# A change to a kernel

A Trainium2 kernel in raw Bass. Each change is traced through the code before it is run; then its result is given, and at the end why.

## The inputs

From the reference program:

~~~python
D_MODEL = 1024
BATCH = 1
SEQ = 1024
DEPTH = 1
N_MIXERS = 4
EPS = 1e-6
CONV_WIDTH = 31
HGRN_EXPAND = 128
HGRN_HEADS = D_MODEL // HGRN_EXPAND
HGRN_CHUNK = 64
POOL_WINDOWS = (2, 4, 8, 16)
POOL_GROUPS = len(POOL_WINDOWS)
POOL_DIM = D_MODEL // POOL_GROUPS
SB_HEADS = 16
SB_HEAD_DIM = D_MODEL // SB_HEADS
SB_BLOCK = 128
MOE_GROUPS = 4
MOE_EXPERTS_PER_GROUP = 8
MOE_EXPERTS = MOE_GROUPS * MOE_EXPERTS_PER_GROUP
MOE_TOP_K = 2
MOE_HIDDEN = D_MODEL // 2
MOE_BLOCK = 128
ATT_HEADS = 8
ATT_KV_HEADS = 2
ATT_HEAD_DIM = 128
ATT_GROUP = ATT_HEADS // ATT_KV_HEADS
ROPE_THETA = 500000.0
ROPE_FRACTION = 4
IDX_HEADS = 4
IDX_DIM = 64
TOPK_MAX = 256
Q_BLOCK = 128
SSM_EXPAND = 2
SSM_D_INNER = SSM_EXPAND * D_MODEL
SSM_HEAD_DIM = 64
SSM_HEADS = SSM_D_INNER // SSM_HEAD_DIM
SSM_GROUPS = 4
SSM_STATE = 128
SSM_CONV = 4
SSM_CHUNK = 128
N_BRANCHES = 2
ATT_Q_DIM = ATT_HEADS * ATT_HEAD_DIM
ATT_KV_DIM = ATT_KV_HEADS * ATT_HEAD_DIM
IDX_ROT_DIM = IDX_DIM // ROPE_FRACTION
def setup_inputs(seed=0):
    out = dict(first_inputs(seed))
    for name, value in second_inputs(seed + 1).items():
        if name != "x":
            out[name + "_2"] = value
    return out
def setup_inputs(seed=0):
    import zlib
    import numpy as np
    out = dict(_drawn_inputs(seed))
    spreads = {}
    factors = {'ada_b': 2.866,
     'norm_mix_g': 4.386,
     'norm_ffn_g': 2.873,
     'conv_b_in': 8.0,
     'conv_b_dw': 7.505,
     'conv_ln_g': 4.34,
     'conv_ln_b': 8.0,
     'moe_b_rg': 8.0,
     'moe_b_re': 8.0,
     'ada_b_2': 8.0,
     'q_norm_g_2': 8.0,
     'k_norm_g_2': 8.0,
     'idx_k_ln_g_2': 8.0,
     'idx_k_ln_b_2': 154.79,
     'conv_b_2': 8.0,
     'd_skip_2': 5.383,
     'ssm_norm_g_2': 3.398}
    for name, (base, spread) in spreads.items():
        noise = np.random.default_rng([zlib.crc32(name.encode()), seed]).standard_normal(out[name].shape)
        drawn = base * np.exp(spread * noise) if base else spread * noise
        out[name] = jnp.asarray(drawn.astype(out[name].dtype))
    for name, factor in factors.items():
        out[name] = (out[name] * factor).astype(out[name].dtype)
    return out
~~~

## The kernel

This version passes the check below. Parts that the changes do not touch are left out, as marked.

~~~python
import numpy as np
from contextlib import ExitStack
import concourse.bass as bass
from concourse import mybir
F32 = mybir.dt.float32
I32 = mybir.dt.int32
U32 = mybir.dt.uint32
BF16 = mybir.dt.bfloat16
F16 = mybir.dt.float16
ALU = mybir.AluOpType
ACT = mybir.ActivationFunctionType
AX = mybir.AxisListType
P = 128
D = 1024
S = 1024
KC = D // P
TT = S // P
HALF = 512
EPS = 1e-6
CONV = 31
GROUPS, PER_GROUP = 4, 8
EXPERTS = GROUPS * PER_GROUP
FFN = D // 2
SLOT_BLOCKS = 2 * S // P + EXPERTS
HEADS, KV_HEADS, HD = 8, 2, 128
IDX_HEADS, IDX_DIM = 4, 64
TOPK = 256
SSM_INNER, SSM_HEADS, SSM_HD, SSM_GROUPS, SSM_N, SSM_CONV = 2048, 32, 64, 4, 128, 4
HPG = SSM_HEADS // SSM_GROUPS
GW = HPG * SSM_HD
BIG = 1.0e30
W_UP = 256.0
# ... lines 33 to 37 left out
PV_AT, PV_N = {}, 0
# ... lines 39 to 54 left out
def zero_fill(k, eng, zeros, done):
    first, parts = 2 * S // P, 4
    n = (SLOT_BLOCKS - first) // parts
    for i in range(parts):
        a = (first + i * n) * P
        eng.dma_start(k.slot_out[a:a + n * P, :].rearrange("(b p) d -> p b d", p=P),
                      zeros.unsqueeze(1).to_broadcast([P, n, D])).then_inc(done, 16)
    return 16 * parts
class Core:
    def __init__(self, nc, ctx, ins):
        self.nc, self.ctx, self.ins, self.sems = nc, ctx, ins, []
    def sb(self, name, shape, dtype=F32, ctx=None):
        return (ctx or self.ctx).enter_context(self.nc.sbuf_tensor(name, shape, dtype))
    def ps(self, name, shape, dtype=F32, ctx=None):
        return (ctx or self.ctx).enter_context(self.nc.psum_tensor(name, shape, dtype))
    def sem(self, name):
        self.sems.append(self.nc.alloc_semaphore(name))
        return self.sems[-1]
# ... lines 73 to 78 left out
    def pv(self, name, i=0, n=1):
        at = PV_AT[name] + i
        return self.params[:, at:at + n]
def chain(eng, sem):
    count = [0]
    def step(ins):
        count[0] += 1
        ins.then_inc(sem, 1)
        eng.wait_ge(sem, count[0])
    return step
def product(nc, out, lhsT, rhs, start, stop):
    (lh, ll), (rh, rl) = lhsT, rhs
# ... lines 91 to 95 left out
def modulation_stage(k):
# ... lines 97 to 100 left out
    with ExitStack() as ctx:
# ... lines 102 to 108 left out
        dve_step = k.sem("mod_dve_step")
# ... lines 110 to 120 left out
        def _(act):
# ... lines 122 to 126 left out
            nc.scalar.activation(csilu[:, 1, :], k.pv("c_2", 0, KC), ACT.Silu).then_inc(c_ready, 1)
        @block.vector
        def _(dve):
            step = chain(dve, dve_step)
            dve.wait_ge(c_ready, 1)
            for j in range(n1 + n2):
# ... lines 133 to 135 left out
                for c in range(KC):
                    src, scale = ring[:, j % slots, c, :], csilu[:, int(j >= n1), c:c + 1]
# ... lines 138 to 166 left out
def norm_transpose_stage(k, name, src, gain, shift, normed_dram=None, raw_dram=None):
    nc = k.nc
    with ExitStack() as ctx:
# ... lines 170 to 176 left out
        dve_step, stored = k.sem(f"{name}_dve_step"), k.sem(f"{name}_stored")
        block = ctx.enter_context(nc.Block())
        groups = KC * 2
        def at(g):
            return g // 2, slice(g % 2 * HALF, (g % 2 + 1) * HALF)
        @block.scalar
        def _(act):
            for t in range(TT):
                nc.scalar.activation(normed[:, t, :], src[:, t, :], ACT.Square,
                                     accum_out=ss[:, t:t + 1]).then_inc(squared, 1)
            act.wait_ge(var_ready, 1)
            nc.scalar.activation(ss[:, :], ss[:, :], ACT.Sqrt).then_inc(std_ready, 1)
            for g in range(groups):
                act.wait_ge(full_out, g + 1)
                c, span = at(g)
                nc.scalar.copy(k.hT[:, 0, c, span], full[:, g % 4]).then_inc(high_out, 1)
        @block.vector
        def _(dve):
# ... lines 195 to 202 left out
            for g in range(groups):
                dve.wait_ge(transposed, g + 1)
                c, span = at(g)
# ... lines 206 to 211 left out
        def _(pool):
            for g in range(groups):
                c, span = at(g)
# ... lines 215 to 230 left out
        if normed_dram is not None:
            @block.sync
            def _(sp):
                for t in range(TT):
                    sp.wait_ge(normed_ready, t + 1)
                    sp.dma_start(normed_dram[t * P:(t + 1) * P, :], normed[:, t, :]).then_inc(stored, 16)
                sp.wait_ge(stored, 16 * TT)
        if raw_dram is not None:
            @block.sync
            def _(sp):
                sp.dma_start(raw_dram.rearrange("(t p) d -> p t d", p=P), src[:, :, :]).then_inc(stored, 16)
                sp.wait_ge(stored, 16)
def high_part(nc, out, w):
    return nc.scalar.activation(out, w, ACT.Copy, scale=W_UP)
def low_part(nc, out, w, high):
    return nc.vector.scalar_tensor_tensor(out, in0=w, scalar=W_UP, in1=high, op0=ALU.mult, op1=ALU.subtract)
def conv_stage(k):
    nc, ins = k.nc, k.ins
    pad = CONV - 1
    with ExitStack() as ctx:
# ... lines 251 to 254 left out
        sig = k.sb("csig", [P, 2, S], ctx=ctx)
        pool_sum = k.sb("cpool_sum", [P, S], ctx=ctx)
        tap = k.sb("ctap", [P, 2, S], ctx=ctx)
        acc = [[k.ps(f"c{n}{i}", [P, S], ctx=ctx) for i in range(2)] for n in "ag"]
        w_in = [k.sem(f"cw_in{i}") for i in range(2)]
        mm_done, sig_done, u_done, conv_done = k.sem("c_mm"), k.sem("c_sig"), k.sem("c_u"), k.sem("c_conv")
        pads, tap_done, tap_added, dve_step = k.sem("c_pads"), k.sem("c_tap"), k.sem("c_tap_added"), k.sem("c_dve")
# ... lines 262 to 290 left out
        def _(act):
# ... lines 292 to 297 left out
            for i in range(KC):
# ... lines 299 to 303 left out
                nc.scalar.activation(sig[:, i % 2], acc[1][i % 2][:, :], ACT.Sigmoid, scale=1.0 / W_UP,
                                     bias=k.pv("conv_b_in", KC + i)).then_inc(sig_done, 1)
                act.wait_ge(u_done, i + 1)
                for j in range(pool_taps):
# ... lines 308 to 310 left out
                    nc.scalar.activation(tap[:, n % 2], u[:, i % 2, j:j + S], ACT.Copy,
                                         scale=w_down[:, i * CONV + j:i * CONV + j + 1]).then_inc(tap_done, 1)
# ... lines 313 to 328 left out
        def _(dve):
# ... lines 330 to 332 left out
            nc.vector.tensor_scalar(b_up[:, :], k.pv("conv_b_in", 0, KC), W_UP, None, ALU.mult).then_inc(pads, 1)
# ... lines 334 to 342 left out
            for i in range(KC):
# ... lines 344 to 348 left out
                nc.vector.scalar_tensor_tensor(
                    u[:, i % 2, pad:pad + S], in0=acc[0][i % 2][:, :], scalar=b_up[:, i:i + 1],
                    in1=sig[:, i % 2], op0=ALU.add, op1=ALU.mult).then_inc(u_done, 1)
# ... lines 352 to 362 left out
def conv_norm_stage(k):
    nc, ins = k.nc, k.ins
    with ExitStack() as ctx:
# ... lines 366 to 369 left out
        var_sb, std_done, scaled, activated, high, dve_step = (
# ... lines 371 to 408 left out
        def _(act):
# ... lines 410 to 417 left out
            for n, (h, c) in enumerate(pieces):
                act.wait_ge(scaled, n + 1)
                nc.scalar.activation(y(h, c), y(h, c), ACT.Silu, bias=k.pv("conv_ln_b", c),
                                     scale=k.pv("conv_ln_g", c)).then_inc(activated, 1)
# ... lines 422 to 426 left out
def token_projection_stage(k, name, actT, gate_cols, out_dram=None, x_from=None):
    nc, w = k.nc, k.next_w
    with ExitStack() as ctx:
        ws = k.sb(f"{name}_ws", [P, 2, KC, D], F16, ctx=ctx)
        gate = k.sb(f"{name}_gate", [P, D], ctx=ctx)
        gated = k.sb(f"{name}_gated", [P, 2, D], ctx=ctx)
        gate_ps = k.ps(f"{name}_gate_ps", [P, D], ctx=ctx)
        acc = [k.ps(f"{name}_ps{i}", [P, D], ctx=ctx) for i in range(3)]
        gate_mm, gate_sb, high, low = (k.sem(f"{name}_{n}") for n in ("gate_mm", "gate_sb", "high", "low"))
        mm_done, gated_done, added, stored = (k.sem(f"{name}_{n}") for n in ("mm", "gated_done", "added", "stored"))
# ... lines 437 to 439 left out
        def _(sp):
            if x_from is not None:
                sp.dma_start(k.x_tok[:, :, :], x_from.rearrange("(t p) d -> p t d", p=P)).then_inc(x_in, 16)
            if out_dram is not None:
                for t in range(TT):
                    sp.wait_ge(added, t + 1)
                    sp.dma_start(out_dram[t * P:(t + 1) * P, :], k.x_tok[:, t, :]).then_inc(stored, 16)
                sp.wait_ge(stored, 16 * TT)
# ... lines 448 to 473 left out
        def _(act):
# ... lines 475 to 478 left out
            nc.scalar.activation(gate[:, :], gate_ps[:, :], ACT.Copy, scale=1.0 / W_UP).then_inc(gate_sb, 1)
# ... lines 480 to 499 left out
def router_stage(k):
    nc, ins = k.nc, k.ins
    NL = GROUPS + EXPERTS
    with ExitStack() as ctx:
        sb = lambda n, s, d=F32: k.sb(f"r_{n}", s, d, ctx=ctx)
# ... lines 505 to 508 left out
        oh1, oh2, mask = sb("oh1", [P, TT, EXPERTS]), sb("oh2", [P, TT, EXPERTS]), sb("mask", [P, TT, EXPERTS])
        goh, gex = sb("goh", [P, TT, GROUPS]), sb("gex", [P, TT, GROUPS])
        c1, m1, m2, e2, gp = (sb(n, [P, TT]) for n in ("c1", "m1", "m2", "e2", "gp"))
        cnt, nb, cum, start, one = (sb(n, [P, EXPERTS]) for n in ("cnt", "nb", "cum", "start", "one"))
# ... lines 513 to 524 left out
        mask_ready, pos_done, dest_ready, zero_sb, zeroed, scattered, tab_in, tab_done, dve_step = (
# ... lines 526 to 555 left out
                nc.tensor.matmul(pos_ps[:, t, :], lhsT=k.const("before"), rhs=mask[:, t, :],
                                 start=t == 0, stop=True)
# ... lines 558 to 573 left out
        def _(dve):
# ... lines 575 to 608 left out
            v.tensor_tensor(mask[:, :, :], oh1[:, :, :], oh2[:, :, :], ALU.add).then_inc(mask_ready, 1)
# ... lines 610 to 651 left out
def experts_stage(k):
# ... lines 653 to 655 left out
    least = 2 * S // P // 2
    with ExitStack() as ctx:
        sb = lambda n, s, d=F32: k.sb(f"m_{n}", s, d, ctx=ctx)
# ... lines 659 to 667 left out
        g_in, u_in, d_in, x_in, y_stored = (two(n) for n in ("g_in", "u_in", "d_in", "x_in", "y_stored"))
# ... lines 669 to 673 left out
        def count(eng):
            return eng.value_load(k.pairs[0:1, 0:1], min_val=least - 3, max_val=SLOT_BLOCKS // 2 - 3) + 3
        @block.sync
        def _(sp):
            pairs = count(sp)
            def load(v, b, first):
# ... lines 680 to 683 left out
                sp.dma_start(wg[:, b], ins["moe_w_gate"][bass.ds(e, 1)].rearrange("e (c p) n -> p (e c) n", p=P)) \
                    .then_inc(g_in[b], 16)
# ... lines 686 to 719 left out
        def _(pe):
# ... lines 721 to 727 left out
            def G(n, b, r, first=False):
                pe.wait_ge(xt_sb, n + 1)
                pe.wait_ge(g_in[b], 16 * r + 16)
# ... lines 731 to 790 left out
        def _(act):
            pairs = count(act)
            def silu(n, first=False):
# ... lines 794 to 796 left out
                nc.scalar.activation(sg[:, :], g_ps[:, :], ACT.Silu).then_inc(sg_done, 1)
# ... lines 798 to 875 left out
def combine_stage(k):
    nc, ins = k.nc, k.ins
    with ExitStack() as ctx:
        sb = lambda n, s, d=F32: k.sb(f"b_{n}", s, d, ctx=ctx)
# ... lines 880 to 884 left out
        gate_mm, gate_sb, f_in, summed, added, squared, var, std, dve_step = (k.sem(f"b_{n}") for n in (
# ... lines 886 to 915 left out
        def _(act):
            act.wait_ge(gate_mm, 1)
            nc.scalar.copy(gate[:, :], gate_ps[:, :]).then_inc(gate_sb, 1)
            for t in range(TT):
# ... lines 920 to 922 left out
                nc.scalar.activation(sq[:, t % 2], k.x_tok[:, t, :], ACT.Square,
                                     accum_out=ss[:, t:t + 1]).then_inc(squared, 1)
# ... lines 925 to 927 left out
        def _(dve):
            step = chain(dve, dve_step)
# ... lines 930 to 950 left out
def alloc_routing(k, ctx):
# ... lines 952 to 954 left out
    k.block_expert = k.sb("block_expert", [P, SLOT_BLOCKS], I32, ctx=ctx)
    k.pairs = k.sb("pairs", [P, 1], I32, ctx=ctx)
    k.normed_dram = k.nc.dram_tensor("normed_tokens", (S, D), F32, kind="Internal").ap()
    k.table_dram = k.nc.dram_tensor("slot_table", (SLOT_BLOCKS * P, 1), F32, kind="Internal").ap()
    k.slot_out = k.nc.dram_tensor("slot_out", (SLOT_BLOCKS * P, D), F32, kind="Internal").ap()
QK_HEADS = HEADS + KV_HEADS
TOKEN_COLS = 1536 + 356
ROPE_A, ROPE_I = HD // 4 // 2, IDX_DIM // 4 // 2
def qkv_stage(k):
# ... lines 964 to 970 stand in the diff
        lnr = sb("lnr", [P, 2, IDX_DIM])
        pos_i, pos = sb("pos_i", [P, TT], I32), sb("pos", [P, TT])
        nf = ROPE_A + ROPE_I
        freq, ang, turns = sb("freq", [P, nf]), sb("ang", [P, TT, nf]), sb("turns", [P, TT, nf])
        sin, cos = sb("sin", [P, TT, nf]), sb("cos", [P, TT, nf])
        ss, mu = sb("ss", [P, 2, QK_HEADS + 1]), sb("mu", [P, 2])
# ... lines 977 to 984 left out
        sq_done, var, std, scaled, gained, ready, ang_ready, trig, dve_step, pool_step = (k.sem(f"q_{n}") for n in (
            "sq_done", "var", "std", "scaled", "gained", "ready", "ang_ready", "trig", "dve_step", "pool_step"))
# ... lines 987 to 1003 left out
        def _(pe):
# ... lines 1005 to 1016 left out
            for t in range(TT):
                for n, (a, b) in enumerate(spans):
                    w_n = w_q[:, :, :, a:b] if n < 2 else w_rest[:, :, :, a - S:b - S]
                    if t:
                        pe.wait_ge(raw_done, 5 * (t - 1) + evac[n])
                    for c in range(KC):
# ... lines 1023 to 1025 left out
                        last = product(nc, mm[n][:, 0:b - a], part(k.hT, c, slice(t * P, (t + 1) * P)),
# ... lines 1027 to 1032 left out
        def _(act):
            for c in range(KC):
                act.wait_ge(w_in[c % 2], 16 * (c // 2 + 1))
                high_part(nc, w_q[:, 0, c, :], raw[:, c % 2, 0:S])
                high_part(nc, w_rest[:, 0, c, 0:rest], raw[:, c % 2, S:TOKEN_COLS]).then_inc(high, 1)
# ... lines 1038 to 1040 left out
            def out(t):
                span = slice(t * P, (t + 1) * P)
# ... lines 1043 to 1056 left out
            for t in range(TT):
                if t >= 2:
                    act.wait_ge(tr_done, 4 * (t - 1))
                for n, (a, b) in enumerate(spans):
                    act.wait_ge(mm_done, 4 * t + n + 1)
                    if n == 2:
                        nc.scalar.activation(raw[:, t % 2, a:a + 256], mm[n][:, 0:256], ACT.Copy,
                                             scale=1.0 / W_UP).then_inc(raw_done, 1)
                        nc.scalar.activation(k.v_tok[:, t, :], mm[n][:, 256:512], ACT.Copy,
                                             scale=1.0 / W_UP).then_inc(raw_done, 1)
                    else:
                        nc.scalar.activation(raw[:, t % 2, a:b], mm[n][:, 0:b - a], ACT.Copy,
                                             scale=1.0 / W_UP).then_inc(raw_done, 1)
# ... lines 1070 to 1090 left out
        def _(dve):
            step = chain(dve, dve_step)
            v = nc.vector
            for c in range(KC):
                dve.wait_ge(high, c + 1)
                low_part(nc, w_q[:, 1, c, :], raw[:, c % 2, 0:S], w_q[:, 0, c, :])
                low_part(nc, w_rest[:, 1, c, 0:rest], raw[:, c % 2, S:TOKEN_COLS],
                         w_rest[:, 0, c, 0:rest]).then_inc(low, 1)
# ... lines 1099 to 1102 left out
            step(v.tensor_scalar(turns[:, :, :], ang[:, :, :], float(1 / (2 * np.pi)), None, ALU.mult))
# ... lines 1104 to 1106 left out
            c2 = float(np.float32(np.round((2 * np.pi - c1) * 2 ** 21) / 2 ** 21))
            for part in (c1, c2, 2 * np.pi - c1 - c2):
                step(v.scalar_tensor_tensor(ang[:, :, :].rearrange("p t f -> p (t f)"),
                                            in0=turns[:, :, :].rearrange("p t f -> p (t f)"), scalar=float(-part),
# ... lines 1111 to 1116 left out
            v.tensor_scalar(cos[:, :, :], cos[:, :, :], -1.0, float(np.pi / 2), ALU.mult, ALU.add).then_inc(ang_ready, 1)
            dve.wait_ge(trig, 1)
            def rope(x, heads, half, at, t):
                cs = cos[:, t, at:at + half].unsqueeze(1).to_broadcast([P, heads, half])
                sn = sin[:, t, at:at + half].unsqueeze(1).to_broadcast([P, heads, half])
# ... lines 1122 to 1129 left out
            for t in range(TT):
# ... lines 1131 to 1136 left out
                step(v.tensor_scalar(k.widx[:, t, :], r[:, 1856:1860], float(IDX_HEADS ** -0.5 * IDX_DIM ** -0.5),
# ... lines 1138 to 1156 left out
                rope(qi, IDX_HEADS, ROPE_I, ROPE_A, t)
                if t >= 2:
                    dve.wait_ge(tr_done, 4 * (t - 1))
                step(v.tensor_copy(kd[:, s], kc_[:, s].unsqueeze(1).to_broadcast([P, 2, IDX_DIM])))
                dve.wait_ge(gained, 2 * t + 2)
                rope(heads, QK_HEADS, ROPE_A, 0, t)
                dve.sem_inc(ready, 1)
def causal(b):
    n = (b + 1) * P
    return n, b * (b + 1) // 2 * P
# ... lines 1167 to 1195 stand in the diff
                n, _ = causal(b)
                for h in range(IDX_HEADS):
                    m = i * IDX_HEADS + h
                    if m >= 2:
                        pe.wait_ge(relu, m - 1)
                    rows = slice(IDX_DIM * (h % 2), IDX_DIM * (h % 2 + 1))
# ... lines 1202 to 1205 left out
                    last.then_inc(sc_done, 1)
                for j in share[i]:
                    pe.wait_ge(high, j + 1)
                    pe.wait_ge(low, j + 1)
                    if j >= 2:
                        pe.wait_ge(pj_out, j - 1)
                    for a in range(0, S, HALF):
                        for c in range(KC):
                            last = product(nc, pj_ps[j % 2][:, a:a + HALF], part(ws, j % 2, c),
                                           part(k.hT, c, slice(a, a + HALF)), c == 0, c == KC - 1)
                    last.then_inc(pj_done, 1)
        @block.scalar
        def _(act):
            def split(j):
                act.wait_ge(w_in[j % 2], 16 * (j // 2 + 1))
                high_part(nc, w[:, j % 2], w[:, j % 2]).then_inc(scaled, 1)
                if j >= 2:
                    act.wait_ge(pj_done, j - 1)
                act.wait_ge(scaled, j + 1)
                nc.scalar.copy(ws[:, 0, j % 2], w[:, j % 2]).then_inc(high, 1)
            split(0)
            for i, b in enumerate(blocks):
                n, _ = causal(b)
# ... lines 1229 to 1246 stand in the diff
                pool.wait_ge(high, j + 1)
                nc.gpsimd.tensor_tensor(ws[:, 1, j % 2], w[:, j % 2], ws[:, 0, j % 2], ALU.subtract) \
                    .then_inc(low, 1)
# ... lines 1250 to 1272 stand in the diff
            step = chain(dve, dve_step)
            v = nc.vector
            dve.wait_ge(fut, 1)
            for b in range(first):
                n, at = causal(b)
# ... lines 1278 to 1292 stand in the diff
    with ExitStack() as ctx:
        sb = lambda n, s, d=F32: k.sb(f"a_{n}", s, d, ctx=ctx)
        sm, pT = sb("sm", [P, 2, S]), sb("pT", [P, 2, S])
        mx, nb, rs = sb("mx", [P, 2]), sb("nb", [P, 2]), sb("rs", [P, 2])
        s_ps = [k.ps(f"a_s{i}", [P, S], ctx=ctx) for i in range(2)]
        t_ps = k.ps("a_t", [P, S], ctx=ctx)
        o_ps = [k.ps(f"a_o{i}", [P, P], ctx=ctx) for i in range(2)]
        s_done, masked, neg, exped, scaled, t_done, t_out, o_done, o_out, dve_step = (k.sem(f"a_{n}") for n in (
            "s_done", "masked", "neg", "exped", "scaled", "t_done", "t_out", "o_done", "o_out", "dve_step"))
        jobs = [(b, h) for b in range(TT) for h in range(HEADS)]
        block = ctx.enter_context(nc.Block())
        @block.tensor
        def _(pe):
            def scores(m):
                b, h = jobs[m]
                n, _ = causal(b)
                if m >= 2:
                    pe.wait_ge(masked, m - 1)
                for a in range(0, n, HALF):
                    e = min(n, a + HALF)
                    last = nc.tensor.matmul(s_ps[m % 2][:, a:e], lhsT=k.qT[:, h, b * P:(b + 1) * P],
                                            rhs=k.kT[:, h // (HEADS // KV_HEADS), a:e], start=True, stop=True)
                last.then_inc(s_done, 1)
            def transposes(m):
                b, h = jobs[m]
# ... lines 1318 to 1324 left out
            def values(m):
                b, h = jobs[m]
# ... lines 1327 to 1334 left out
            for m in range(-2, len(jobs)):
                if m + 2 < len(jobs):
                    scores(m + 2)
                if 0 <= m + 1 < len(jobs):
# ... lines 1339 to 1342 left out
        def _(act):
            def exps(m):
                n, _ = causal(jobs[m][0])
                act.wait_ge(neg, m + 1)
                nc.scalar.activation(sm[:, m % 2, 0:n], sm[:, m % 2, 0:n], ACT.Exp, bias=nb[:, m % 2:m % 2 + 1],
                                     scale=scale, accum_out=rs[:, m % 2:m % 2 + 1]).then_inc(exped, 1)
            for m in range(-2, len(jobs)):
                if 0 <= m + 1 < len(jobs):
                    n, _ = causal(jobs[m + 1][0])
# ... lines 1352 to 1355 left out
                if m + 2 < len(jobs):
                    exps(m + 2)
        @block.vector
        def _(dve):
            step = chain(dve, dve_step)
            v = nc.vector
            def out(m):
                b, h = jobs[m]
                dve.wait_ge(o_done, m + 1)
                z = k.z_att[:, h, b * P:(b + 1) * P]
                nc.vector.tensor_tensor(z, o_ps[m % 2][:, :], z, ALU.mult).then_inc(o_out, 1)
            def mask(m):
                n, at = causal(jobs[m][0])
# ... lines 1369 to 1372 left out
                v.tensor_tensor_reduce(out=sm[:, s, 0:n], in0=s_ps[s][:, 0:n], in1=k.bias[:, at:at + n], scale=1.0,
                                       scalar=-3.0e38, op0=ALU.add, op1=ALU.max,
                                       accum_out=mx[:, s:s + 1]).then_inc(masked, 1)
                dve.wait_ge(masked, m + 1)
                v.tensor_scalar(nb[:, s:s + 1], mx[:, s:s + 1], -scale, None, ALU.mult).then_inc(neg, 1)
            def normalise(m):
                n, _ = causal(jobs[m][0])
# ... lines 1380 to 1383 left out
            for m in range(-2, len(jobs)):
                if 0 <= m + 1 < len(jobs):
                    normalise(m + 1)
                if m + 2 < len(jobs):
                    mask(m + 2)
                if m >= 0:
                    out(m)
def branch_att_stage(k):
    nc, ins = k.nc, k.ins
    with ExitStack() as ctx:
# ... lines 1394 to 1399 stand in the diff
        stored = k.sem("ba_stored")
        block = ctx.enter_context(nc.Block())
        @block.sync
        def _(sp):
            for j in range(KC):
                if j >= 2:
# ... lines 1406 to 1414 stand in the diff
            for j in range(KC):
                pe.wait_ge(high, j + 1)
                pe.wait_ge(low, j + 1)
                if j >= 2:
                    pe.wait_ge(out, j - 1)
                for c in range(KC):
# ... lines 1421 to 1423 left out
                    for a in range(0, S, HALF):
                        last = product(nc, acc[j % 2][:, a:a + HALF], part(ws, j % 2, c),
                                       part(oT, c, slice(a, a + HALF)), c == 0, c == KC - 1)
                last.then_inc(done, 1)
        @block.scalar
        def _(act):
            def split(j):
                act.wait_ge(w_in[j % 2], 16 * (j // 2 + 1))
                if j >= 2:
                    act.wait_ge(done, j - 1)
                high_part(nc, ws[:, 0, j % 2], w[:, j % 2]).then_inc(high, 1)
            nc.scalar.copy(oT[:, 0, 0, :], k.z_att[:, 0, :]).then_inc(o_high, 1)
            split(0)
            for c in range(1, KC):
                nc.scalar.copy(oT[:, 0, c, :], k.z_att[:, c, :]).then_inc(o_high, 1)
# ... lines 1439 to 1441 left out
        def _(dve):
# ... lines 1443 to 1446 left out
            for c in range(KC):
                dve.wait_ge(o_high, c + 1)
                nc.vector.tensor_tensor(oT[:, 1, c, :], k.z_att[:, c, :], oT[:, 0, c, :], ALU.subtract).then_inc(o_low, 1)
                if c == 0:
                    split(0)
            for j in range(KC):
# ... lines 1453 to 1460 stand in the diff
        sb = lambda n, s=(P, TT, SSM_HEADS), d=F32: k.sb(f"d_{n}", list(s), d, ctx=ctx)
        rows = sb("rows", (P, 2, SSM_HEADS))
        x, u, w1, lnw, eq = sb("x"), sb("u"), sb("w1"), sb("lnw"), sb("eq")
        sums = [k.ps(f"d_ps{i}", [P, TT, SSM_HEADS], ctx=ctx) for i in range(3)]
        r_in, a_done, absx, exped, plus, logged, adt_ready, summed, expsum, dve_step = (k.sem(f"d_{n}") for n in (
            "r_in", "a_done", "absx", "exped", "plus", "logged", "adt_ready", "summed", "expsum", "dve_step"))
# ... lines 1467 to 1473 left out
        def _(act):
# ... lines 1475 to 1481 left out
            for src, dst in zip(sums, (k.e_cum, k.e_after, k.e_all)):
                last = nc.scalar.activation(dst[:, :, :], src[:, :, :], ACT.Exp)
            last.then_inc(expsum, 1)
        @block.tensor
        def _(pe):
            pe.wait_ge(adt_ready, 1)
            for n, tri in enumerate(("upto", "after", "ones")):
# ... lines 1489 to 1492 left out
        def _(dve):
            step = chain(dve, dve_step)
# ... lines 1495 to 1505 left out
            step(v.tensor_scalar(eq[:, :, :], w1[:, :, :], 0.0, None, ALU.is_equal))
# ... lines 1507 to 1519 left out
def ssm_inputs_stage(k, g):
# ... lines 1521 to 1523 left out
    with ExitStack() as ctx:
        sb = lambda n, s, d=F32: k.sb(f"i{g}_{n}", s, d, ctx=ctx)
# ... lines 1526 to 1531 left out
        pads, pj_done, u_done, conv, act_done, tr_done, tr_out, dve_step, high, low = (
            k.sem(f"i{g}_{n}") for n in ("pads", "pj_done", "u_done", "conv", "act_done", "tr_done",
# ... lines 1534 to 1555 left out
        def _(pe):
# ... lines 1557 to 1565 left out
            for j in range(6):
# ... lines 1567 to 1574 left out
                last.then_inc(pj_done, 1)
# ... lines 1576 to 1617 left out
        def _(act):
            def split(j):
                act.wait_ge(w_in[j % 2], 16 * (j // 2 + 1))
                if j >= 2:
                    act.wait_ge(pj_done, j - 1)
                high_part(nc, ws[:, 0, j % 2], w[:, j % 2]).then_inc(high, 1)
            def activate(j):
                act.wait_ge(conv, j + 1)
                nc.scalar.activation(dsts[j], dsts[j], ACT.Silu, bias=k.pv("conv_b_2", tiles[j])).then_inc(act_done, 1)
            def out(j):
                for h in range(2):
                    act.wait_ge(tr_done, 2 * j + h + 1)
                    dst = k.x_ssm[:, 4 * h:4 * h + 4, j * P:(j + 1) * P] if j < 4 else k.B_tok[:, 4 * h:4 * h + 4, :]
                    nc.scalar.copy(dst, tr[h][:, :].rearrange("p (t q) -> p t q", q=P)).then_inc(tr_out, 1)
            split(0)
            for j in range(6):
# ... lines 1634 to 1638 left out
                act.wait_ge(pj_done, j + 1)
                if j >= 2:
                    act.wait_ge(conv, j - 1)
                nc.scalar.activation(u[:, j % 2, pad:pad + S], pj[j % 2][:, :], ACT.Copy,
                                     scale=1.0 / W_UP).then_inc(u_done, 1)
# ... lines 1644 to 1649 left out
            for t in range(TT):
                act.wait_ge(z_done, t + 1)
                nc.scalar.activation(k.z_ssm[:, t, :], z_ps[t % 2][:, :], ACT.Silu, scale=1.0 / W_UP).then_inc(z_out, 1)
def ssm_scan_stage(k, g):
    nc, ins = k.nc, k.ins
    heads = slice(g * HPG, (g + 1) * HPG)
    with ExitStack() as ctx:
        sb = lambda n, s, d=F32: k.sb(f"y{g}_{n}", s, d, ctx=ctx)
# ... lines 1658 to 1675 left out
        jobs = [(m, a) for a in (0, HALF) for m in range(KC)]
# ... lines 1677 to 1682 left out
        def accumulate(dve, j):
            m, a = jobs[j]
            dst = k.y_ssm[:, m, a:a + HALF]
            dve.wait_ge(q["br_done"], j + 1)
            if g == 0:
                nc.vector.tensor_scalar(dst, bank(j), 1.0 / W_UP, None, ALU.mult).then_inc(q["br_out"], 1)
# ... lines 1689 to 1711 left out
        def _(pe):
            def segments(t):
                span = slice(t * P, (t + 1) * P)
# ... lines 1715 to 1750 left out
            for t in range(TT + 2):
                s = t % 2
                span = slice(t * P, (t + 1) * P)
# ... lines 1754 to 1779 left out
        def _(act):
# ... lines 1781 to 1787 left out
            for t in range(TT + 2):
                if t + 1 < TT:
                    decay(t + 1)
                if 1 <= t <= TT:
                    act.wait_ge(q["gated"], t)
                    nc.scalar.activation(sq[:, :], k.z_ssm[:, t - 1, :], ACT.Square,
                                         accum_out=ss[:, t - 1:t]).then_inc(q["squared"], 1)
                    act.wait_ge(q["squared"], t)
                    nc.scalar.activation(ss[:, t - 1:t], ss[:, t - 1:t], ACT.Sqrt, bias=eps[:, :],
                                         scale=1.0 / GW).then_inc(q["std"], 1)
# ... lines 1798 to 1801 left out
                if t < 4:
                    if t == 0:
                        act.wait_ge(k.w_branch_in, 16)
                    nc.scalar.activation(ws[:, 0, t], w[:, t], ACT.Copy, scale=gain[:, t:t + 1]).then_inc(q["w_high"], 1)
        @block.vector
        def _(dve):
# ... lines 1808 to 1810 left out
            v.tensor_scalar(gain[:, :], k.pv("ssm_norm_g_2", 4 * g, 4), W_UP, None, ALU.mult).then_inc(q["small"], 1)
            dve.wait_ge(q["small"], 2)
            for t in range(TT + 2):
                s = t % 2
                if t < TT:
# ... lines 1816 to 1845 left out
                    v.tensor_tensor(z, z, y[:, :], ALU.mult).then_inc(q["gated"], 1)
                    dve.wait_ge(q["gated"], t + 1)
# ... lines 1848 to 1866 left out
def merge_stage(k):
    nc, ins = k.nc, k.ins
    with ExitStack() as ctx:
        w = k.sb("mg_w", [P, 2, KC, P], ctx=ctx)
        ws = k.sb("mg_ws", [P, 2, 2, KC, P], F16, ctx=ctx)
        sig, att = k.sb("mg_sig", [P, 2, S], ctx=ctx), k.sb("mg_att", [P, KC, S], ctx=ctx)
        att_in = [k.sem(f"mg_att_in{j}") for j in range(KC)]
        acc = [k.ps(f"mg_ps{i}", [P, S], ctx=ctx) for i in range(2)]
        w_in = [k.sem(f"mg_w_in{i}") for i in range(2)]
        done, out, mul, added, high, low, m_high, m_low = (k.sem(f"mg_{n}") for n in (
# ... lines 1877 to 1879 left out
        def _(sp):
            for j in range(KC):
# ... lines 1882 to 1885 left out
                sp.dma_start(att[:, j, :], k.att_dram[j]).then_inc(att_in[j], 16)
# ... lines 1887 to 1889 left out
        def _(pe):
            for j in range(KC):
# ... lines 1892 to 1895 left out
                for a in range(0, S, HALF):
                    for c in range(KC):
                        last = product(nc, acc[j % 2][:, a:a + HALF], part(ws, j % 2, c),
                                       part(k.hT, c, slice(a, a + HALF)), c == 0, c == KC - 1)
                last.then_inc(done, 1)
        @block.scalar
        def _(act):
            def split(j):
                act.wait_ge(w_in[j % 2], 16 * (j // 2 + 1))
                if j >= 2:
                    act.wait_ge(done, j - 1)
                high_part(nc, ws[:, 0, j % 2], w[:, j % 2]).then_inc(high, 1)
            split(0)
            for j in range(KC):
                if j + 1 < KC:
                    split(j + 1)
                act.wait_ge(done, j + 1)
                if j >= 2:
                    act.wait_ge(added, j - 1)
                nc.scalar.activation(sig[:, j % 2], acc[j % 2][:, :], ACT.Sigmoid, scale=1.0 / W_UP).then_inc(out, 1)
                act.wait_ge(added, j + 1)
                nc.scalar.copy(k.merged[:, 0, j, :], att[:, j, :]).then_inc(m_high, 1)
        @block.vector
        def _(dve):
# ... lines 1920 to 1924 left out
            for j in range(KC):
# ... lines 1926 to 1928 left out
                nc.vector.tensor_tensor(sig[:, j % 2], sig[:, j % 2], k.y_ssm[:, j, :], ALU.mult).then_inc(mul, 1)
                dve.wait_ge(mul, j + 1)
                dve.wait_ge(att_in[j], 16)
                nc.vector.tensor_tensor(att[:, j, :], att[:, j, :], sig[:, j % 2], ALU.add).then_inc(added, 1)
                dve.wait_ge(m_high, j + 1)
                nc.vector.tensor_tensor(k.merged[:, 1, j, :], att[:, j, :], k.merged[:, 0, j, :], ALU.subtract)
def mixer_program(nc, ins, out):
    with ExitStack() as ctx:
# ... lines 1937 to 1940 left out
        k.att_dram = nc.dram_tensor("gated_att", (KC, P, S), F32, kind="Internal").ap()
        k.hT = k.sb("hT", [P, 2, KC, S], F16)
        with ExitStack() as first:
            k.x_tok = k.sb("x_tok", [P, TT, D], ctx=first)
            alloc_routing(k, first)
            modulation_stage(k)
            with ExitStack() as c:
# ... lines 1948 to 1958 left out
            combine_stage(k)
            norm_transpose_stage(k, "two", k.x_tok, k.gain[:, 2 * KC:3 * KC], k.mod[:, 6 * KC:7 * KC],
                                 raw_dram=k.x_dram)
        k.clear_semaphores()
        second_block(k, out)
def second_block(k, out):
# ... lines 1965 to 1978 stand in the diff
    k.clear_semaphores()
    with ExitStack() as s:
        k.y_ssm = k.sb("y_ssm", [P, KC, S], ctx=s)
        with ExitStack() as grp:
            k.dt, k.adt, k.e_cum, k.e_after, k.e_all = (
                k.sb(n, [P, TT, SSM_HEADS], ctx=grp) for n in ("dt", "adt", "e_cum", "e_after", "e_all"))
# ... lines 1985 to 1989 left out
            k.w_group, k.ws_group = k.sb("w_group", [P, KC, GW], ctx=grp), k.sb("ws_group", [P, 2, KC, GW], F16, ctx=grp)
            k.yT = k.sb("yT", [P, 2, 4, S], F16, ctx=grp)
# ... lines 1992 to 1996 left out
        k.merged = k.sb("merged", [P, 2, KC, S], F16, ctx=s)
# ... lines 1998 to 2047 left out
~~~

## The check

Each version is built for the chip and then run in the instruction-level simulator with its race detector on. The run must end, and the outputs must be finite and agree with the reference within bounds. A version can fail by a data race, a semaphore race, a deadlock, NaN or inf, wrong values, a read of memory that it has not written, or a refusal by the build. The simulator fills memory that was never written with NaN and refuses most reads of bytes that still belong to an earlier tile.

## Change 1, to the kernel above

~~~diff
--- before.py
+++ after.py
@@ -964,7 +964,7 @@
     nc, ins = k.nc, k.ins
     with ExitStack() as ctx:
         sb = lambda n, s, d=F32: k.sb(f"q_{n}", s, d, ctx=ctx)
-        w_q, w_rest = (x[:, :, :].bitcast(F16).rearrange("p c (s n) -> p s c n", s=2) for x in (k.g_att, k.z_att))
+        w_q, w_rest = (x[:, :, :].bitcast(F16).rearrange("p c (s n) -> p s c n", s=2) for x in (k.ws_q, k.z_att))
         raw = sb("raw", [P, 2, TOKEN_COLS])
         sq = sb("sq", [P, QK_HEADS * HD])
         gq = sb("gq", [P, 2, HD])
@@ -1167,29 +1167,41 @@
 def select_stage(k):
     nc, ins = k.nc, k.ins
     first = TOPK // P
-    NEVER = -3.0e38
     with ExitStack() as ctx:
         sb = lambda n, s, d=F32: k.sb(f"s_{n}", s, d, ctx=ctx)
         w, scaled = sb("w", [P, 2, KC, P]), k.sem("s_scaled")
         ws = sb("ws", [P, 2, 2, KC, P], F16)
         high, low = k.sem("s_high"), k.sem("s_low")
-        rl, work, best = sb("rl", [P, 2, S]), sb("work", [P, 2, S]), sb("best", [P, 2, 8])
+        blocks = list(range(first, TT))
+        work_at = [sum(P * (b + 1) for b in blocks[:i]) for i in range(len(blocks) + 1)]
+        rl, work, sig = sb("rl", [P, 2, S]), sb("work", [P, work_at[-1]]), sb("sig", [P, 2, S])
+        mask, ties, rank = sb("mask", [P, 3, S], BF16), sb("ties", [P, S]), sb("rank", [P, S])
+        found, cand, kept = (sb(n, [P, len(blocks)], I32) for n in ("found", "cand", "kept"))
+        count, room = sb("count", [P, len(blocks)]), sb("room", [P, len(blocks)])
         future = sb("future", [P, P])
         sc_ps = [k.ps(f"s_sc{i}", [P, S], ctx=ctx) for i in range(2)]
         pj_ps = [k.ps(f"s_pj{i}", [P, S], ctx=ctx) for i in range(2)]
         w_in = [k.sem(f"s_w_in{i}") for i in range(2)]
-        pj_done, pj_out, sc_done, relu, used, scored, picked, fut, dve_step, pool_step = (k.sem(f"s_{n}") for n in (
-            "pj_done", "pj_out", "sc_done", "relu", "used", "scored", "picked", "fut", "dve_step", "pool_step"))
-        blocks = list(range(first, TT))
-        jobs = [(dst, func, n) for dst, func in ((k.z_att, ACT.Silu), (k.g_att, ACT.Sigmoid)) for n in range(KC)]
-        share = [range(16 * i // len(blocks), 16 * (i + 1) // len(blocks)) for i in range(len(blocks))]
+        pj_done, pj_out, sc_done, relu, used, scored, counted, fut, dve_step = (k.sem(f"s_{n}") for n in (
+            "pj_done", "pj_out", "sc_done", "relu", "used", "scored", "counted", "fut", "dve_step"))
+        stored, relu_sb = [k.sem(f"s_stored{n}") for n in range(2)], k.sem("s_relu_sb")
+        groups = [range(0, 1), range(1, 3), range(3, 6)]
+        share = [range(2 * KC * i // len(blocks), 2 * KC * (i + 1) // len(blocks)) for i in range(len(blocks))]
         block = ctx.enter_context(nc.Block())
         @block.sync
         def _(sp):
-            for j in range(len(jobs)):
+            for j in range(2 * KC):
                 if j >= 2:
                     sp.wait_ge(low, j - 1)
                 sp.dma_start(w[:, j % 2], ins["w_gates"][j]).then_inc(w_in[j % 2], 16)
+                if j >= KC + 2:
+                    sp.wait_ge(pj_out, j - 1)
+                    sp.dma_start(k.att_dram[j - KC - 2], sig[:, j % 2]).then_inc(stored[j % 2], 16)
+            for j in range(2 * KC, 2 * KC + 2):
+                sp.wait_ge(pj_out, j - 1)
+                sp.dma_start(k.att_dram[j - KC - 2], sig[:, j % 2]).then_inc(stored[j % 2], 16)
+            for n in range(2):
+                sp.wait_ge(stored[n], 16 * KC // 2)
         @block.tensor
         def _(pe):
             for i, b in enumerate(blocks):
@@ -1229,18 +1241,23 @@
                 for h in range(IDX_HEADS):
                     m = i * IDX_HEADS + h
                     act.wait_ge(sc_done, m + 1)
-                    if m >= 2:
-                        act.wait_ge(used, m - 1)
+                    if m >= 2 and (m - 2) % IDX_HEADS:
+                        act.wait_ge(used, m - 2 - (m - 2) // IDX_HEADS)
                     nc.scalar.activation(rl[:, m % 2, 0:n], sc_ps[m % 2][:, 0:n], ACT.Relu).then_inc(relu, 1)
+                    act.wait_ge(relu, m + 1)
+                    dst = work[:, work_at[i]:work_at[i + 1]] if h == 0 else rl[:, m % 2, 0:n]
+                    nc.scalar.activation(dst, rl[:, m % 2, 0:n], ACT.Copy,
+                                         scale=k.widx[:, b, h:h + 1]).then_inc(relu_sb, 1)
                 for j in share[i]:
-                    dst, func, n_ = jobs[j]
-                    if j + 1 < len(jobs):
+                    if j + 1 < 2 * KC:
                         split(j + 1)
                     act.wait_ge(pj_done, j + 1)
-                    nc.scalar.activation(dst[:, n_, :], pj_ps[j % 2][:, :], func, scale=1.0 / W_UP).then_inc(pj_out, 1)
+                    if j >= KC + 2:
+                        act.wait_ge(stored[j % 2], 16 * ((j - KC) // 2))
+                    dst, func = (k.z_att[:, j, :], ACT.Silu) if j < KC else (sig[:, j % 2], ACT.Sigmoid)
+                    nc.scalar.activation(dst, pj_ps[j % 2][:, :], func, scale=1.0 / W_UP).then_inc(pj_out, 1)
         @block.gpsimd
         def _(pool):
-            step = chain(pool, pool_step)
             nc.gpsimd.tensor_scalar(future[:, :], k.const("before"), -BIG, None, ALU.mult).then_inc(fut, 1)
             pool.wait_ge(fut, 1)
             def split(j):
@@ -1250,23 +1267,15 @@
             split(0)
             for i, b in enumerate(blocks):
                 n, _ = causal(b)
-                wk = work[:, i % 2, 0:n]
-                if i >= 2:
-                    pool.wait_ge(picked, i - 1)
-                for h in range(IDX_HEADS):
+                wk = work[:, work_at[i]:work_at[i + 1]]
+                for h in range(1, IDX_HEADS):
                     m = i * IDX_HEADS + h
-                    pool.wait_ge(relu, m + 1)
-                    r = rl[:, m % 2, 0:n]
-                    if h == 0:
-                        nc.gpsimd.tensor_scalar(wk, r, k.widx[:, b, h:h + 1], None, ALU.mult).then_inc(used, 1)
-                    else:
-                        step(nc.gpsimd.tensor_scalar(r, r, k.widx[:, b, h:h + 1], None, ALU.mult))
-                        nc.gpsimd.tensor_tensor(wk, wk, r, ALU.add).then_inc(used, 1)
-                    pool.wait_ge(used, m + 1)
-                nc.gpsimd.tensor_tensor(work[:, i % 2, b * P:n], work[:, i % 2, b * P:n], future[:, :],
-                                        ALU.add).then_inc(scored, 1)
+                    pool.wait_ge(relu_sb, m + 1)
+                    nc.gpsimd.tensor_tensor(wk, wk, rl[:, m % 2, 0:n], ALU.add).then_inc(used, 1)
+                    pool.wait_ge(used, m - i)
+                nc.gpsimd.tensor_tensor(wk[:, b * P:n], wk[:, b * P:n], future[:, :], ALU.add).then_inc(scored, 1)
                 for j in share[i]:
-                    if j + 1 < len(jobs):
+                    if j + 1 < 2 * KC:
                         split(j + 1)
         @block.vector
         def _(dve):
@@ -1278,15 +1287,39 @@
                 if b:
                     v.memset(k.bias[:, at:at + b * P], 0.0)
                 v.tensor_copy(k.bias[:, at + b * P:at + n], future[:, :])
-            for i, b in enumerate(blocks):
-                n, at = causal(b)
-                wk = work[:, i % 2, 0:n]
-                dve.wait_ge(scored, i + 1)
-                for r in range(TOPK // 8):
-                    step(v.max(best[:, r % 2], wk))
-                    step(v.match_replace(wk, best[:, r % 2], wk, NEVER))
-                v.tensor_scalar(k.bias[:, at:at + n], wk, NEVER / 2, -BIG, ALU.is_gt, ALU.mult).then_inc(picked, 1)
-            dve.wait_ge(picked, len(blocks))
+            scores = lambda i: work[:, work_at[i]:work_at[i + 1]]
+            def counts(group, threshold, op):
+                for i in group:
+                    v.tensor_scalar(mask[:, i % 3, 0:P * (blocks[i] + 1)], scores(i), threshold(i), 0.0, op, ALU.add,
+                                    accum_out=count[:, i:i + 1]).then_inc(counted, 1)
+                    done[0] += 1
+                dve.wait_ge(counted, done[0])
+            done = [0]
+            for group in groups:
+                span = slice(group[0], group[-1] + 1)
+                f, c, kp, cnt = found[:, span], cand[:, span], kept[:, span], count[:, span]
+                dve.wait_ge(scored, group[-1] + 1)
+                counts(group, lambda i: 0.0, ALU.is_ge)
+                step(v.tensor_scalar(f, cnt, TOPK - 0.5, -1.0, ALU.is_lt, ALU.mult))
+                step(v.tensor_scalar(c, f, 1 << 30, None, ALU.bitwise_xor))
+                for bit in range(30, -1, -1):
+                    counts(group, lambda i: cand[:, i:i + 1].bitcast(F32), ALU.is_ge)
+                    step(v.tensor_scalar(kp, cnt, TOPK - 0.5, float(1 << bit), ALU.is_ge, ALU.mult))
+                    if bit:
+                        v.scalar_tensor_tensor(c, in0=kp, scalar=1 << (bit - 1), in1=f, op0=ALU.bitwise_xor,
+                                               op1=ALU.bitwise_xor)
+                    step(v.tensor_tensor(f, f, kp, ALU.bitwise_xor))
+                least = lambda i: found[:, i:i + 1].bitcast(F32)
+                counts(group, least, ALU.is_gt)
+                step(v.tensor_scalar(room[:, span], cnt, -1.0, float(TOPK), ALU.mult, ALU.add))
+                for i in group:
+                    n, at = causal(blocks[i])
+                    e, r = ties[:, 0:n], rank[:, 0:n]
+                    step(v.tensor_scalar(e, scores(i), least(i), None, ALU.is_equal))
+                    step(v.tensor_tensor_scan(r, e, e, 0.0, ALU.add, ALU.max))
+                    step(v.scalar_tensor_tensor(e, in0=r, scalar=room[:, i:i + 1], in1=e, op0=ALU.is_le, op1=ALU.mult))
+                    step(v.scalar_tensor_tensor(e, in0=scores(i), scalar=least(i), in1=e, op0=ALU.is_gt, op1=ALU.add))
+                    step(v.tensor_scalar(k.bias[:, at:at + n], e, -1.0, BIG, ALU.add, ALU.mult))
 def attention_stage(k):
     nc = k.nc
     scale = float(HD ** -0.5)
@@ -1394,6 +1427,7 @@
         w = k.sb("ba_w", [P, 2, KC, P], ctx=ctx)
         ws = k.sb("ba_ws", [P, 2, 2, KC, P], F16, ctx=ctx)
         oT = k.sb("ba_o", [P, 2, KC, S], F16, ctx=ctx)
+        gated, g_in = k.sb("ba_gated", [P, KC, S], ctx=ctx), k.sem("ba_g_in")
         acc = [k.ps(f"ba_ps{i}", [P, S], ctx=ctx) for i in range(2)]
         w_in = [k.sem(f"ba_w_in{i}") for i in range(2)]
         done, out, high, low, o_high, o_low = (k.sem(f"ba_{n}") for n in ("done", "out", "high", "low", "o_high", "o_low"))
@@ -1406,9 +1440,11 @@
                     sp.wait_ge(high, j - 1)
                     sp.wait_ge(low, j - 1)
                 sp.dma_start(w[:, j % 2], ins["w_branch_att"][j]).then_inc(w_in[j % 2], 16)
+                if j == 1:
+                    sp.dma_start(gated[:, :, :], k.att_dram.rearrange("c p s -> p c s")).then_inc(g_in, 16)
             for j in range(KC):
                 sp.wait_ge(out, j + 1)
-                sp.dma_start(k.att_dram[j], k.g_att[:, j, :]).then_inc(stored, 16)
+                sp.dma_start(k.att_dram[j], gated[:, j, :]).then_inc(stored, 16)
             sp.wait_ge(stored, 16 * KC)
         @block.tensor
         def _(pe):
@@ -1453,8 +1489,9 @@
                 if j + 1 < KC:
                     split(j + 1)
                 dve.wait_ge(done, j + 1)
-                nc.vector.scalar_tensor_tensor(k.g_att[:, j, :], in0=acc[j % 2][:, :], scalar=1.0 / W_UP,
-                                               in1=k.g_att[:, j, :], op0=ALU.mult, op1=ALU.mult).then_inc(out, 1)
+                dve.wait_ge(g_in, 16)
+                nc.vector.scalar_tensor_tensor(gated[:, j, :], in0=acc[j % 2][:, :], scalar=1.0 / W_UP,
+                                               in1=gated[:, j, :], op0=ALU.mult, op1=ALU.mult).then_inc(out, 1)
 def step_sizes_stage(k):
     nc, ins = k.nc, k.ins
     with ExitStack() as ctx:
@@ -1965,14 +2002,15 @@
     ctx = k.ctx
     k.dt_raw, k.widx = k.sb("dt_raw", [P, TT, SSM_HEADS]), k.sb("widx", [P, TT, IDX_HEADS])
     with ExitStack() as att:
-        k.g_att = k.sb("g_att", [P, KC, S], ctx=att)
         k.z_att = k.sb("z_att", [P, KC, S], ctx=att)
         k.qT, k.kT = k.sb("qT", [P, HEADS, S], ctx=att), k.sb("kT", [P, KV_HEADS, S], ctx=att)
         k.v_tok = k.sb("v_tok", [P, TT, KV_HEADS * HD], ctx=att)
         k.bias = k.sb("bias", [P, TT * (TT + 1) // 2 * P], BF16, ctx=att)
         with ExitStack() as idx:
             k.qidxT, k.kidxT = k.sb("qidxT", [P, 2, S], ctx=idx), k.sb("kidxT", [P, S], ctx=idx)
-            qkv_stage(k)
+            with ExitStack() as q_weights:
+                k.ws_q = k.sb("ws_q", [P, KC, S], ctx=q_weights)
+                qkv_stage(k)
             select_stage(k)
         attention_stage(k)
         branch_att_stage(k)
~~~

### Trace

1. The hunks, in order.
 - qkv: `w_q` becomes a view of `k.ws_q` instead of `k.g_att`.
 - select allocations: `work` becomes one region per block. `sig`, `mask`, `ties`, `rank` and small int and float columns appear, `best` goes, and `stored[2]`, `relu_sb`, `counted` replace `picked`, `pool_step`.
 - select sync: stores `sig` slots to `k.att_dram`.
 - select scalar: a second activation per head scales by `k.widx`; gates go to `sig`.
 - select gpsimd: adds only.
 - select vector: bitwise threshold search replaces max and match_replace.
 - branch_att: `gated` is loaded from `att_dram`, replacing `k.g_att`.
 - second_block: `g_att` goes; `ws_q` lives only around `qkv_stage`.

2. `w_q` and space. `ws_q` is [P, KC, S] F32, the shape `g_att` had, so the F16 view has the same s, c, n. It is freed before select, and `w_q` is local to qkv. In select, 32768 B of `g_att` leave. `work` is 33*128*4 = 16896 B against 8192, `sig` adds 8192, `mask` 6144, `ties` and `rank` 8192: about 31 KiB of growth against 32 KiB freed. branch_att swaps 32 KiB for 32 KiB. Space closes. Every printed use of `g_att` has been changed.

3. Sync and `sig`. Does the store take the right job? At trip j=10, `pj_out` >= 9 means jobs 0..8 are out; the store takes `sig[:, 0]` (job 8) to `att_dram[0]`. At j=15 job 13 goes to row 5. The trailing trips 16 and 17 store jobs 14 and 15 to rows 6 and 7. Act at job 10 waits `stored[0]` >= 16 (job 8's store), at job 11 `stored[1]` >= 16, at job 15 `stored[1]` >= 48 (jobs 9, 11, 13). Each semaphore gets four increments of 16; `16 * KC // 2` = 64 matches. Two stores never share a semaphore in flight: job 10's store needs `pj_out` 11, which follows act's wait for job 8's store. That satisfies the DMA page's one-semaphore-per-slot caution.

4. Can the sync queue deadlock? Trip j issues load j first, then waits for job j-2. Act at job j calls `split(j + 1)`, whose load follows sync's wait for job j-2, already done. Act at job 10 needs job 8's store, issued at trip 10, which needs `low` 9 and job 8. Behind the block's head adds, Pool's `low` for j+1 needs only `high`, which act issues before its wait for `pj_done` j+1. No cycle.

5. Act and `rl`. For m=2, (m-2)%4 = 0, so there is no wait on `used`. Who last read `rl[:, 0]`? The Copy of m=0 into `work`, on act itself. Between them stands `act.wait_ge(relu, 2)`, met by the Relu of m=1, which is behind that Copy in the FIFO; the Trainium skill gives ScalarE as strict FIFO. For m=3 the wait is `used` >= 1 (pool's add for m=1). For m=4 it is 2 (m=2), for m=5 it is 3 (m=3), for m=6 none (m=4 is h=0). For m=23 it is 21-5 = 16: block 5, h=1 is the 16th add. Exact. The Relu-to-Copy read-after-write is held by `act.wait_ge(relu, m + 1)`. A [P, 1] `scale` pointer is legal. PE's reuse of `sc_ps` still waits on `relu`, incremented by the only PSUM reader.

6. Pool. At i=0 h=1 it waits `relu_sb` >= 2, which covers the h=0 Copy into `work` as well, since one in-order engine increments it. `used` >= m-i: 1, 2, 3, then m=5 gives 4, last m=23 gives 18. All six blocks times three adds are 18. The `future` add follows that wait, and `future` follows `fut`. Nothing overwrites a work region, so dropping `picked` loses no needed wait. All its operands are SBUF.

7. Vector ordering. `counts` writes `mask` slots i%3; the largest group, 3..5, uses 0, 1, 2. `done` totals the increments, and the wait follows the whole group before `cnt` is read. The write of `c` carries no increment; the following `step` on `f` does. Is `cand` safe for the next `counts`? The wait is on a later instruction of the same in-order engine, and the retained `low_part` pair in qkv also signals only its second write. Is the write of `f` safe against the preceding read of `f` by `c`? Both streams run in order over the same elements, and VectorE's DRAIN starts the next op only after the pipe empties; the Trainium skill warns of stale reads after writes, not of this direction.

8. Threshold arithmetic. `f` is 0 or -1 (all bits set). Positive case: bits are set from 30 down, first candidate 2.0. Negative case: first candidate 0xBFFFFFFF, about -2.0, and clearing a bit raises the value, so the order is monotone in both. `kp` is 0 or 2^bit, exact from fp32 to int32. `c` = kp ^ 2^(bit-1) ^ old f equals new f with the next bit flipped; `f ^= kp` then agrees. Can a candidate be NaN? In the negative case the tested bit is cleared in the exponent, so no; once a bit of the exponent is cleared the rest stays finite. In the positive case exponent all ones needs scores above 2^127. After 31 bits, `f` is the largest float with count >= 256, the 256th score. Blocks start at b=2, so every row has at least 257 valid keys and -1e30 entries are not chosen.

9. Zeros. When many scores are exactly 0, `f` starts at 0 and no positive candidate keeps 256, so `least` = 0.0 and ties are counted there; -0.0 compares equal. When fewer than 256 are >= 0, the threshold is truly negative. Closed.

10. Operand legality. Xor uses I32 tensors and integer immediates; the Trainium skill states that in raw-bit mode an immediate is a raw 32-bit pattern and raw bits pass exactly. How the builder encodes a Python int is not printed, but arithmetic scalars are passed as floats and bitwise ones as ints, consistent with that. `cand` bitcast to F32 is a [P, 1] pointer. Accumulation goes to F32 `count`; only the discarded 0/1 mask is BF16. That `accum_out` sums with op1 = add rests on the builder; the 0.0 operand is neutral under it.

11. Ties and bias. The scan gives max(state + e, e), the running count of ties; `r <= room` keeps the first `room` of them. `e` becomes 1 for chosen keys, and (e-1)*BIG is 0 or -1e30, the old bias values. Every read here follows a `step`.

12. branch_att. The load of `gated` is issued at j == 1; select's sync drained its stores before the block ended. DVE waits `g_in` 16 before touching `gated`, and sync overwrites `att_dram[j]` only after `out` j+1, so the DRAM read is complete. Merge then reads the gated rows.

13. Weighing. No printed line gives a failure. The riskiest accesses are the unwaited `rl` reuse after h=0, closed by `act.wait_ge(relu, m + 1)` of the next head in a FIFO, and `cand`, closed by the `step` on `f`. What remains is the builder's treatment of integer immediates and `accum_out`. The forecast is a pass.

Verdict before the run: it passes the check (chance of passing: 77 in 100).

### Result

The version passed the check.

## Why change 1 passed

A near version failed with a data race:

~~~text
RaceCondition: Single-core race (core 0)
WRITE(s_mask) without proper synchronization with prior op WRITE(s_mask) which is DVE instruction #1380, but this WRITE is only synchronized with DVE instructions through #1379.
Prior Instruction I-8547 : DVE TensorScalarPtr wait:S[s_scored]>=3 out=[dt.bfloat16@s_mask_set:[[1024, 128], [1, 512]], dt.float32@s_count_set+1:[[6, 128], [1, 1]]] in=[dt.float32@s_work_set+384:[[4224, 128], [1, 512]], 0, 0] op0=AluOpType.is_ge reverse0=False op1=AluOpType.add reverse1=False apply_transpose=False is_tensor_scalar_addr=False is_scalar_tensor_tensor=False is_tensor_tensor_scan=False negate_second_output=False  update:S[s_counted]++1
[cut]
~~~

From that version to this one:

~~~diff
--- before.py
+++ after.py
@@ -1176,5 +1176,5 @@
         work_at = [sum(P * (b + 1) for b in blocks[:i]) for i in range(len(blocks) + 1)]
         rl, work, sig = sb("rl", [P, 2, S]), sb("work", [P, work_at[-1]]), sb("sig", [P, 2, S])
-        mask, ties, rank = sb("mask", [P, S], BF16), sb("ties", [P, S]), sb("rank", [P, S])
+        mask, ties, rank = sb("mask", [P, 3, S], BF16), sb("ties", [P, S]), sb("rank", [P, S])
         found, cand, kept = (sb(n, [P, len(blocks)], I32) for n in ("found", "cand", "kept"))
         count, room = sb("count", [P, len(blocks)]), sb("room", [P, len(blocks)])
@@ -1291,5 +1291,5 @@
             def counts(group, threshold, op):
                 for i in group:
-                    v.tensor_scalar(mask[:, 0:P * (blocks[i] + 1)], scores(i), threshold(i), 0.0, op, ALU.add,
+                    v.tensor_scalar(mask[:, i % 3, 0:P * (blocks[i] + 1)], scores(i), threshold(i), 0.0, op, ALU.add,
                                     accum_out=count[:, i:i + 1]).then_inc(counted, 1)
                     done[0] += 1
~~~

The easiest place to break is `counts`. Inside `for i in group:` the `tensor_scalar` instructions are issued back to back, and `dve.wait_ge(counted, done[0])` comes only after the whole group. Two instructions of one group therefore must not write the same bytes.

`mask[:, i % 3, ...]` with `mask` as `[P, 3, S]` ensures this. The groups are 0, then 1 and 2, then 3 to 5, so the slots are 0, then 1 and 2, then 0, 1 and 2. Reuse across calls follows the wait on `counted`. The other output, `count[:, i:i + 1]`, is a separate column per block.

The near version wrote `mask[:, 0:...]` in every trip. Its message names a WRITE of `s_mask` against DVE instruction #1380, with the later write synchronized only through #1379. The prior instruction waits for `s_scored` >= 3 and reads `s_work` at 384, width 512, into `s_count` column 1. That is i = 1 in the first `counts` of the two-block group. The later write is likely i = 2; the message does not print it. Group 0 has one block and cannot collide.

The rule comes from the message: two unwaited DVE writes to the same bytes are a race here, even on one engine. The `mask` of `select_stage` is never read in the printed lines, and the near version was not run on a chip.

The trace in hindsight. The forecast was right. Step 7 decided it: it gave the group 3 to 5 the slots 0, 1, 2 and put the wait after the group. Step 13 then ranked `rl` and `cand` as riskiest and left out `mask`, the place where the near version failed.

Step 7 is false in "VectorE's DRAIN starts the next op only after the pipe empties": the VectorE page adds that a next op that is not held starts earlier, and held depends on start quadrants. The pass shows that the checker accepts the unwaited read of `f` before its rewrite; it does not settle that pair on the chip.

Step 10 rested on a guess about integer immediates and `accum_out`; the pass settles both for build and simulator.

To carry over. When several instructions of one engine other than TensorE are issued before a single wait, check that all their outputs are disjoint, including a scratch output kept only for the sake of `accum_out`.
